# A change to a kernel

A Trainium2 kernel in Tile. Each change is traced through the code before it is run; then its result is given, and at the end why.

## The inputs

From the reference program:

~~~python
D_MODEL = 1024
BATCH = 1
SEQ = 1024
DEPTH = 1
DEC_BATCH = 8
DEC_SEQ = 8
PAST_LEN = 4096
PAGE_SIZE = 128
HEAD_DIM = 64
CONV_WIDTH = 3
A_WIDTH = D_MODEL // 4
B_HEADS = (3 * D_MODEL // 8) // HEAD_DIM
C_Q_HEADS = (3 * D_MODEL // 8) // HEAD_DIM
C_KV_HEADS = C_Q_HEADS // 3
B_WIDTH = B_HEADS * HEAD_DIM
C_WIDTH = C_Q_HEADS * HEAD_DIM
C_KV_WIDTH = C_KV_HEADS * HEAD_DIM
MIX_WIDTH = A_WIDTH + B_WIDTH + C_WIDTH
IN_WIDTH = 3 * A_WIDTH + 3 * B_WIDTH + C_WIDTH + 2 * C_KV_WIDTH
DILATIONS = ((128, 1), (512, 4), (2048, 16))
B_WINDOW_MAX = 2048
C_WINDOW = 128
BLOCK = 128
D_FF = -(-8 * D_MODEL // (3 * 256)) * 256
EPS = 1e-6
ATTN_SCALE = HEAD_DIM ** -0.5
kernel_name = "hybrid_conv_dilated_swa_decoder_step"
_drawn_inputs = setup_inputs
def setup_inputs(seed: int = 0) -> dict:
    key = jax.random.key(seed)
    ks = iter(jax.random.split(key, 32))
    nrm = lambda shape, scale=1.0: jax.random.normal(next(ks), shape, jnp.float32) * scale
    wb = min(B_WINDOW_MAX, PAST_LEN)
    wc = min(C_WINDOW, PAST_LEN)
    return {
        "x_prompt": nrm((BATCH, SEQ, D_MODEL)),
        "x_sample": nrm((DEC_BATCH, DEC_SEQ, D_MODEL)),
        "state_conv": nrm((DEPTH, DEC_BATCH, CONV_WIDTH - 1, A_WIDTH)),
        "cache_b_k": nrm((DEPTH, DEC_BATCH, wb, B_HEADS, HEAD_DIM)),
        "cache_b_v": nrm((DEPTH, DEC_BATCH, wb, B_HEADS, HEAD_DIM)),
        "cache_c_k": nrm((DEPTH, DEC_BATCH, wc, C_KV_HEADS, HEAD_DIM)),
        "cache_c_v": nrm((DEPTH, DEC_BATCH, wc, C_KV_HEADS, HEAD_DIM)),
        "c_prompt": nrm((BATCH, D_MODEL)),
        "c_sample": nrm((DEC_BATCH, D_MODEL)),
        "w_mod": nrm((DEPTH, D_MODEL, 6 * D_MODEL), 0.5 * D_MODEL ** -0.5),
        "b_mod": nrm((DEPTH, 6 * D_MODEL), 0.02),
        "norm_mix": 1.0 + nrm((DEPTH, D_MODEL), 0.02),
        "norm_ffn": 1.0 + nrm((DEPTH, D_MODEL), 0.02),
        "w_in": nrm((DEPTH, D_MODEL, IN_WIDTH), D_MODEL ** -0.5),
        "conv_w": nrm((DEPTH, CONV_WIDTH, A_WIDTH), CONV_WIDTH ** -0.5),
        "sinks": nrm((DEPTH, C_Q_HEADS)),
        "w_out": nrm((DEPTH, MIX_WIDTH, D_MODEL), MIX_WIDTH ** -0.5),
        "w_gate_up": nrm((DEPTH, D_MODEL, 2 * D_FF), D_MODEL ** -0.5),
        "w_down": nrm((DEPTH, D_FF, D_MODEL), D_FF ** -0.5),
        "norm_final": 1.0 + nrm((D_MODEL,), 0.02),
    }
def setup_inputs(seed=0):
    import zlib
    import numpy as np
    out = dict(_drawn_inputs(seed))
    spreads = {}
    factors = {'norm_ffn': 8.0, 'sinks': 8.0, 'norm_final': 2.833}
    for name, (base, spread) in spreads.items():
        noise = np.random.default_rng([zlib.crc32(name.encode()), seed]).standard_normal(out[name].shape)
        drawn = base * np.exp(spread * noise) if base else spread * noise
        out[name] = __import__('jax').numpy.asarray(drawn.astype(out[name].dtype))
    for name, factor in factors.items():
        out[name] = (out[name] * factor).astype(out[name].dtype)
    return out
~~~

## The kernel

This version passes the check below. Parts that the changes do not touch are left out, as marked.

~~~python
from contextlib import ExitStack
import numpy as np
import concourse.bass as bass
import concourse.tile as tile
from concourse import mybir
F32 = mybir.dt.float32
F32R = mybir.dt.float32r
AF = mybir.ActivationFunctionType
OP = mybir.AluOpType
PSUM = bass.MemoryType.PSUM
D = 1024
KC = 8
SEQ = 1024
NS = 64
T = SEQ + NS
DB = 8
DS = 8
WB = 2048
MRAW = 8
SXB = 2
ORDER0 = "m0 x0 w0 m1 x1 x2 x3 m2 x4 x5 x6 m3 x7 w1 m4 m5 m6 m7".split()
SQ_AFTER = ((0, 1), (2, 3), (4, 5), (6, 7), (), (), (), ())
RSTD_AFTER = 3
NWHOLE = 4
MSPB = 4
MSUBG = True
RSTD_P = 500
SMALL_G = False
HG = range(1, 8)
ADDE = "vvvvvvvv"
RAWB = 5
SPB = 4
HRAW = 6
HSP = 4
PTB = 3
NATK = 1000
NATV = 1000
POOLN = 5
MODN = (1,) * 12
MOD2 = 0
NPRE = 2
SUB1 = 2
SUB2 = 2
SUB3 = 1000
DFF = 2816
NFF = DFF // 128
EPS = 1e-6
BIG = 1.0e30
GRP = ((0, 364), (364, 362), (726, 362))
FF_GROUPS = ((0, 4), (4, 4), (8, 4), (12, 4), (16, 4), (20, 2))
def build(nc, tc, d):
    st = tc.tile_pool
    with st(name="const", bufs=1) as cst, st(name="rows", bufs=1) as rows, \
            st(name="act", bufs=1) as actp, st(name="stream", bufs=1) as stream, \
            st(name="psum", bufs=1, space=PSUM) as psum:
        _build(nc, tc, d, cst, rows, actp, stream, psum)
def _build(nc, tc, d, cst, rows, actp, stream, psum):
    V, S, G, PE, SP = nc.vector, nc.scalar, nc.gpsimd, nc.tensor, nc.sync
    state = {"n": 0, "copies": [], "sub": SUB1}
    start = ExitStack()
    stp = start.enter_context(tc.tile_pool(name="start", bufs=1))
    def ps_tile(tag):
        bufs = {"g": 3, "s": 2, "t": 2, "o": 1}[tag]
        return psum.tile([128, 512], F32, tag=tag, bufs=bufs, name="ps_" + tag)
    def row(name):
        return rows.tile([128, T], F32, tag="row", bufs=10, name=name)
    def act_tile():
        return actp.tile([128, 2, KC, 364], F32R, tag="act", bufs=3, name="act")
    def halves(raw, cols, pool, tag, bufs, sub):
        sp = pool.tile([128, 2, 512], F32R, tag=tag, bufs=bufs, name=tag)
        S.activation(sp[:, 0, :cols], raw[:, :cols], AF.Copy)
        sub.tensor_tensor(sp[:, 1, :cols], raw[:, :cols], sp[:, 0, :cols].bitcast(F32), op=OP.subtract)
        return sp
    def load(src, cols=512, pool=None, tag="wraw", bufs=RAWB):
        raw = (pool or stream).tile([128, 512], F32, tag=tag, bufs=bufs, name=tag)
        SP.dma_start(raw[:, :cols], src)
        return raw
    def split(src, sub=None):
        state["n"] += 1
        return halves(load(src), 512, stream, "wsp", SPB, sub or (G if state["n"] % state["sub"] == 0 else V))
    def next_copy(after):
        if state["copies"]:
            with tc.issue_after(after.ins):
                dst, src = state["copies"].pop(0)
                S.dma_start(dst, src)
# ... lines 86 to 95 left out
    cT = stp.tile([128, KC, 9], F32, name="cT")
    S.dma_start(cT, d["cT"])
    sel = cst.tile([18, 9], F32, name="sel")
    S.dma_start(sel, d["sel"])
    ident = cst.tile([128, 128], F32, name="ident")
# ... lines 101 to 103 left out
    def mod_load(t, pool, bufs, tag="mraw"):
        mraw[t] = [load(d["wmod"][t, q], 512, pool, tag, bufs) for q in range(4)]
    biasT = cst.tile([128, 48], F32, name="biasT")
    G.dma_start(biasT, d["bT"])
    gT = cst.tile([128, 24], F32, name="gT")
    G.dma_start(gT, d["gT"])
    convw = cst.tile([128, 2, 3], F32, name="convw")
    G.dma_start(convw, d["convw"])
    sinkB = cst.tile([128, 6], F32, name="sinkB")
    G.dma_start(sinkB, d["sinkB"])
    sinkS = cst.tile([128, 3], F32, name="sinkS")
    G.dma_start(sinkS, d["sinkS"])
    ones = cst.tile([128, 1], F32, name="ones")
# ... lines 117 to 121 left out
    MOD = cst.tile([128, 48, 9], F32, name="MOD")
    csil = stp.tile([128, KC, 9], F32, name="csil")
    S.activation(csil, cT, AF.Silu)
    csp = cst.tile([128, KC, 18], F32R, name="csp")
# ... lines 126 to 128 left out
    for n in ("kc", "vc", "qc0", "qc1", "qc2", "k0", "q0", "v0", "k1", "q1", "v1", "k2", "q2", "v2"):
        smp[n] = cst.tile([128, NS], F32, name="smp_" + n)
    mixS = cst.tile([128, 8, NS], F32, name="mixS")
    mixs = [mixS[:, i, :] for i in range(8)]
    def bc(ap):
        return ap.to_broadcast([128, DB, DS])
    def bi(ap):
        return ap.rearrange("p (b i) -> p b i", b=DB)
    def modb(blk):
        return MOD[:, blk, 1:9][:, :, None].to_broadcast([128, DB, DS])
    MOD_TILES = [(k, 8 + k) for k in range(8)] + [(16 + 2 * k, 17 + 2 * k) for k in range(4)] + \
                [(24 + k, 32 + k) for k in range(8)] + [(40 + 2 * k, 41 + 2 * k) for k in range(4)]
    MSUB = G if MSUBG else V
    def mod_tile(t, pool, sb, whole, sub, tag="msp", bank="g"):
        ps = ps_tile(bank)
        for q, raw in enumerate(mraw.pop(t)):
# ... lines 145 to 156 left out
    def mod_out(t, ps, m, ps2):
        ev = cst.tile([18, 256], F32, tag="modev", bufs=1, name="modev")
# ... lines 159 to 162 left out
        for j, blk in enumerate(MOD_TILES[t]):
# ... lines 164 to 168 left out
            else:
                V.tensor_scalar(MOD[:, blk, :], ps2[:, 256 + j * 16:265 + j * 16], biasT[:, blk:blk + 1], None,
                                op0=OP.add)
    def mm3(ps, sp, kcs, a, n, koff=0, first=True, last=True, acol=None):
        m = len(kcs)
        for j, (wk, ak) in enumerate(kcs):
            w_hi, w_lo = sp(0, wk), sp(1, wk)
            PE.matmul(ps[:, :n], lhsT=w_hi, rhs=a(0, ak), start=first and j == 0, stop=False)
            PE.matmul(ps[:, :n], lhsT=w_hi, rhs=a(1, ak), start=False, stop=False)
            PE.matmul(ps[:, :n], lhsT=w_lo, rhs=a(0, ak), start=False, stop=last and j == m - 1)
    def wsel(sp):
        w = sp.rearrange("p h (k c) -> p h k c", c=128)
        return lambda h, k: w[:, h, k, :]
    def asel(acts, g):
        n = GRP[g][1]
        return lambda h, k: acts[g][:, h, k, :n]
    def gemm(src, acts, gs, evac):
        pss = {g: ps_tile("g") for g in gs}
        for hf in range(2):
            w = split(src[hf])
            for g in gs:
                mm3(pss[g], wsel(w), [(k, hf * 4 + k) for k in range(4)], asel(acts, g), GRP[g][1],
                    first=(hf == 0), last=(hf == 1))
                if hf:
                    ins = evac(pss[g], g)
        return ins
    def inv_rms(pool, sums, n):
        v = pool.tile([128, n], F32, tag="ir_v", bufs=2, name="ir_v")
        y = pool.tile([128, n], F32, tag="ir_y", bufs=2, name="ir_y")
        t = pool.tile([128, n], F32, tag="ir_t", bufs=2, name="ir_t")
        V.tensor_scalar(v, sums, 1.0 / D, EPS, op0=OP.mult, op1=OP.add)
        S.activation(y, v, AF.Sqrt)
        V.reciprocal(y, y)
        V.tensor_mul(t, y, y)
        V.tensor_mul(t, t, v)
        V.tensor_scalar(t, t, -0.5, 1.5, op0=OP.mult, op1=OP.add)
        V.tensor_mul(y, y, t)
        return y
# ... lines 207 to 217 left out
    acc = stp.tile([128, 1152], F32, name="acc0")
    G.memset(acc[:, T:], 1.0)
    TX = T + 10
    gps = [[ps_tile("g") for _ in range(3)], [ps_tile("s"), ps_tile("s"), ps_tile("t")]]
    def square(k):
        if k == 0:
            S.activation(acc[:, :T], xr[0], AF.Square)
        else:
            sq = row("sq")
            S.activation(sq, xr[k], AF.Square)
            V.tensor_add(acc[:, :T], acc[:, :T], sq)
# ... lines 229 to 243 left out
    for k in range(KC):
        mod_tile(k, stp, MSPB, k < NWHOLE, MSUB, bank="o" if k % 2 else "t")
        r, s = xr[k], MOD[:, 8 + k, 0:1]
        sx = stp.tile([128, 2, TX], F32R, tag="sx", bufs=SXB, name="sx")
        ts = stp.tile([128, NS + 10], F32, tag="tsx", bufs=2, name="tsx")
# ... lines 249 to 266 left out
    for k in range(KC):
        r, s, t = xr[k], MOD[:, 8 + k, 0:1], MOD[:, k, 0:1]
        V.scalar_tensor_tensor(r[:, :SEQ], r[:, :SEQ], s, rrow[:, :SEQ], op0=OP.mult, op1=OP.mult)
        E = G if SMALL_G else V
# ... lines 271 to 281 left out
        for g, (c0, n) in enumerate(GRP):
# ... lines 283 to 286 left out
            else:
                S.activation(hi, r[:, c0:c0 + n], AF.Copy)
                G.tensor_tensor(lo, r[:, c0:c0 + n], hi.bitcast(F32), op=OP.subtract)
    def evac_plain(ps, g, r, s, scale=1.0):
        c0, n = GRP[g]
        m = min(n, SEQ - c0)
        ins = S.activation(r[:, c0:c0 + m], ps[:, :m], AF.Copy, scale=scale)
        if g == 2:
            ins = S.activation(s, ps[:, m:n], AF.Copy, scale=scale)
        return ins
    def proj(blk, evac):
        return gemm(d["w_in"][blk], h, range(3), evac)
    prow = {}
    prow_n = [0]
    mods = list(range(8, 24))
    def late_mod(n):
        for _ in range(min(n, len(mods))):
            t = mods.pop(0)
            mod_load(t, stream, RAWB, "wraw")
            state["n"] += 1
            mod_tile(t, stream, SPB, False, G if state["n"] % state["sub"] == 0 else V, "wsp")
    def proj_plain(blk, name):
        r = prow[name] = row("p_" + name)
        scale = -0.125 if name[0] == "q" else 1.0
        next_copy(proj(blk, lambda ps, g: evac_plain(ps, g, r, smp[name], scale)))
        late_mod(MODN[prow_n[0]])
        prow_n[0] += 1
    bias2 = cst.tile([128, 2, 9], F32, name="bias2")
# ... lines 315 to 317 left out
        for g, (c0, n) in enumerate(GRP):
# ... lines 319 to 326 left out
    mix = [None] * 8
    with tc.tile_pool(name="attn", bufs=1) as at:
        maskB = at.tile([128, SEQ], F32, name="maskB")
        SP.dma_start(maskB, d["maskB"])
        maskC = at.tile([128, 256], F32, name="maskC")
        SP.dma_start(maskC, d["maskC"])
        def kv_stacks(kn, vn):
            kr, vr = prow[kn], prow[vn]
            KH = []
            KL = at.tile([128, SEQ], F32R, tag="KL", bufs=1, name="KL")
            for hd in range(2):
                kh = at.tile([128, SEQ], F32R, tag="KH", bufs=2, name="KH")
                o = 64 * hd
                S.activation(kh[o:o + 64, :], kr[o:o + 64, :SEQ], AF.Copy)
                G.dma_start(kh[64 - o:128 - o, :], kh[o:o + 64, :])
                G.tensor_tensor(KL[o:o + 64, :], kr[o:o + 64, :SEQ], kh[o:o + 64, :].bitcast(F32),
                                op=OP.subtract)
                KH.append(kh)
            Vt = at.tile([128, 8, 2, 2, 64], F32R, tag="V", bufs=1, name="Vt")
            for q in range(2):
                ps = ps_tile("t")
                for k in range(4):
                    PE.transpose(ps[:, k * 128:(k + 1) * 128], vr[:, (q * 4 + k) * 128:(q * 4 + k + 1) * 128],
                                 ident)
                pv = ps.rearrange("p (k h d) -> p k h d", k=4, h=2)
                S.activation(Vt[:, q * 4:q * 4 + 4, :, 0, :], pv, AF.Copy)
                V.tensor_tensor(Vt[:, q * 4:q * 4 + 4, :, 1, :], pv,
                                Vt[:, q * 4:q * 4 + 4, :, 0, :].bitcast(F32), op=OP.subtract)
            return KH, KL, Vt
        def attend(qn, stacks, mixrow, sinks=None):
# ... lines 357 to 359 left out
            for hd in range(2):
                o = 64 * hd
                for j in range(4):
                    QS = at.tile([128, 256], F32R, tag="QS", bufs=3, name="QS")
# ... lines 364 to 367 left out
                    P = []
                    for qi in range(2):
# ... lines 370 to 372 left out
                        Sb = at.tile([128, 1024], F32, tag="S", bufs=3, name="Sb")
                        st = at.tile([128, 8], F32, tag="st", bufs=4, name="st")
# ... lines 375 to 416 left out
                    for ch in chunks:
# ... lines 418 to 425 left out
                        PT = at.tile([128, 2, 512], F32R, tag="PT", bufs=3, name="PT")
# ... lines 427 to 436 left out
                    tmp = at.tile([64, 256], F32, tag="fold", bufs=2, name="fold")
# ... lines 438 to 440 left out
        SP.dma_start(d["cv_p"], prow["vc"][:, SEQ - 128:SEQ])
        SP.dma_start(d["kc_n"], smp["kc"])
        SP.dma_start(d["vc_n"], smp["vc"])
        stacks = kv_stacks("kc", "vc")
        for j in range(3):
            proj_plain(2 + j, f"qc{j}")
            mix[5 + j] = row(f"mixC{j}")
            attend(f"qc{j}", stacks, mix[5 + j], [sinkB[:, j:j + 1], sinkB[:, 3 + j:4 + j]])
        for p in range(3):
            for x, nm in enumerate(("k", "q", "v")):
                proj_plain(5 + 3 * p + x, f"{nm}{p}")
            SP.dma_start(d["bk_p"][p], prow[f"k{p}"][:, :SEQ])
            SP.dma_start(d["bv_p"][p], prow[f"v{p}"][:, :SEQ])
            SP.dma_start(d["bk_n"][p], smp[f"k{p}"])
            SP.dma_start(d["bv_n"][p], smp[f"v{p}"])
            stacks = kv_stacks(f"k{p}", f"v{p}")
            mix[2 + p] = row(f"mixB{p}")
            attend(f"q{p}", stacks, mix[2 + p])
    def conv_group():
        for a in range(2):
            u, cv = row("u"), row("cv")
            ext = cst.tile([128, DB, 10], F32, tag="ext", bufs=1, name="ext")
            SP.dma_start(ext[:, :, 0:2], d["convs"][a])
            proj(14 + 3 * a, lambda ps, g: S.activation(u[:, GRP[g][0]:GRP[g][0] + GRP[g][1]],
                                                        ps[:, :GRP[g][1]], AF.Copy))
            def ev_x(ps, g):
                c0, n = GRP[g]
                return V.tensor_tensor(u[:, c0:c0 + n], u[:, c0:c0 + n], ps[:, :n], op=OP.mult)
            proj(15 + 3 * a, ev_x)
            V.tensor_copy(ext[:, :, 2:10], bi(u[:, SEQ:]))
            w = [convw[:, a, i:i + 1] for i in range(3)]
            V.tensor_scalar(cv[:, :SEQ], u[:, :SEQ], w[2], None, op0=OP.mult)
            V.scalar_tensor_tensor(cv[:, 1:SEQ], u[:, 0:SEQ - 1], w[1], cv[:, 1:SEQ], op0=OP.mult, op1=OP.add)
            V.scalar_tensor_tensor(cv[:, 2:SEQ], u[:, 0:SEQ - 2], w[0], cv[:, 2:SEQ], op0=OP.mult, op1=OP.add)
            cs = bi(cv[:, SEQ:])
            V.tensor_scalar(cs, ext[:, :, 2:10], w[2], None, op0=OP.mult)
            V.scalar_tensor_tensor(cs, ext[:, :, 1:9], w[1], cs, op0=OP.mult, op1=OP.add)
            V.scalar_tensor_tensor(cs, ext[:, :, 0:8], w[0], cs, op0=OP.mult, op1=OP.add)
            SP.dma_start(d["conv_p"][a], u[:, SEQ - 2:SEQ])
            SP.dma_start(d["conv_s"][a], ext[:, :, 8:10])
            mix[a] = cv
            def ev_g(ps, g):
                c0, n = GRP[g]
                m = min(n, SEQ - c0)
                ins = V.tensor_tensor(cv[:, c0:c0 + m], cv[:, c0:c0 + m], ps[:, :m], op=OP.mult)
                if g == 2:
                    ins = V.tensor_tensor(mixs[a], cv[:, SEQ:], ps[:, m:n], op=OP.mult)
                return ins
            proj(16 + 3 * a, ev_g)
    ORDER = range(KC)
    mx, x1 = [], []
    def split_mix():
        mx.extend(act_tile() for _ in range(3))
        for g, (c0, n) in enumerate(GRP):
            m = min(n, SEQ - c0)
            for k in ORDER:
                S.activation(mx[g][:, 0, k, :m], mix[k][:, c0:c0 + m], AF.Copy)
                V.tensor_tensor(mx[g][:, 1, k, :m], mix[k][:, c0:c0 + m], mx[g][:, 0, k, :m].bitcast(F32),
                                op=OP.subtract)
        for k in range(KC):
            r = row(f"x1_{k}")
            SP.dma_start(r, d["xT"][k])
            x1.append(r)
    state["sub"] = SUB2
    samp = ExitStack()
    sm = samp.enter_context(tc.tile_pool(name="samp", bufs=1))
    SM = sm.tile([128, 1424], F32, name="SM")
    SP.dma_start(SM[64:128, :], d["maskS"])
    bm = sm.tile([64, 8, DB], F32, name="bm")
    SP.dma_start(bm, d["bm"])
    foldI = sm.tile([96, 48], F32, name="foldI")
    SP.dma_start(foldI, d["foldI"])
    QZ = [sm.tile([128, 576], F32R, name=f"QZ{i}") for i in range(2)]
    for q in QZ:
        G.memset(q.bitcast(F32), 0.0)
    def new_values(names):
        w = 128 * len(names)
        vn = sm.tile([NS, 2, w], F32R, name="vn_" + names[0])
        ps = ps_tile("t")
        for x, nme in enumerate(names):
            PE.transpose(ps[:NS, x * 128:(x + 1) * 128], smp[nme], ident)
        S.activation(vn[:, 0, :], ps[:NS, :w], AF.Copy)
        V.tensor_tensor(vn[:, 1, :], ps[:NS, :w], vn[:, 0, :].bitcast(F32), op=OP.subtract)
        return vn
    def lo_eng():
        state["n"] += 1
        return G if state["n"] % POOLN == 0 else V
    def pt_tile():
        return sm.tile([128, 1056], F32R, tag="PTs", bufs=PTB, name="PTs")
    def stream_parts(parts, sp=None, whole=False):
        raw = sm.tile([128, 512], F32, tag="hraw", bufs=HRAW, name="hraw")
# ... lines 532 to 538 left out
        if sp is None:
            sp = sm.tile([128, 2, 512], F32R, tag="hsp", bufs=HSP, name="hsp")
# ... lines 541 to 543 left out
    def native(n):
        state["nat"] = state.get("nat", 0) + 1
        return state["nat"] % n == 0
    def products(ps, lhsT, rhs, first, last):
        m = rhs.shape[1]
        for hl in range(m):
            PE.matmul(ps, lhsT=lhsT if m == 2 else lhsT.bitcast(F32), rhs=rhs[:, hl], start=first and hl == 0,
                      stop=last and hl == m - 1)
    KNS = {}
    for n in ("kc", "k0", "k1", "k2"):
        KNS[n] = sm.tile([128, 2, NS], F32R, name="KN_" + n)
        S.activation(KNS[n][:, 0, :], smp[n], AF.Copy)
        G.tensor_tensor(KNS[n][:, 1, :], smp[n], KNS[n][:, 0, :].bitcast(F32), op=OP.subtract)
    def spread_q(combos):
        state["q"] = state.get("q", 0) + 1
        Q = QZ[state["q"] % 2]
# ... lines 560 to 575 left out
    def score(ps, c, w, q, x, rhs):
        products(ps[:, c:c + w], q(x), rhs, x == 0, x == 3)
    def mins(ps, n, dst, mask, init, out):
        V.tensor_tensor(dst, ps[64:128, :n], mask, op=OP.add)
        V.tensor_tensor_reduce(dst, ps[0:64, :n], dst, scale=1.0, scalar=init, op0=OP.add, op1=OP.min,
                               accum_out=out)
    def probs(c0, nk, st, m, bmi, place, sink=None):
# ... lines 583 to 588 left out
        S.activation(Sb, Sb, AF.Exp, scale=-1.0, bias=m, accum_out=st[:, 3:4])
        V.reciprocal(st[:, 4:5], st[:, 3:4])
        V.tensor_scalar(Sb[:, :n], Sb[:, :n], st[:, 4:5], None, op0=OP.mult)
        px = sm.tile([64, DB, DS], F32, tag="px", bufs=1, name="px")
# ... lines 593 to 611 left out
    def fold_out(ob, b, fcol, base):
        n = len(fcol)
        pb = ps_tile("t")
        for x in range(n):
            for p in range(3):
                c = (p * n + x) * 16
                PE.matmul(pb[:, c:c + 16], lhsT=ob[:, fcol[x][p]:fcol[x][p] + 128],
                          rhs=foldI[:, p * 16:p * 16 + 16], start=True, stop=True)
        pbv = pb[:, :48 * n].rearrange("p (c b x) -> p c b x", c=3, b=n)
        for hd in range(2):
            o = 64 * hd
            dst = mixS[o:o + 64, base:base + 3, b * 8:b * 8 + 8 * n].rearrange("p c (b x) -> p c b x", b=n)
            V.tensor_copy(dst, pbv[o:o + 64, :, :, hd * 8:hd * 8 + 8])
    def new_st():
        return sm.tile([64, 8], F32, tag="stb", bufs=2, name="stb")
    vnc, vnb = new_values(["vc"]), new_values(["v0", "v1", "v2"])
    def sample_c(bh):
        bs = slice(bh * 4, bh * 4 + 4)
        ksp = pt_tile()[:, :1024].rearrange("p (h c) -> p h c", h=2)
        stream_parts([(d["cck"][:, bs], 512, 4)], ksp)
        vsp = pt_tile()[:, :1024].rearrange("p (h c) -> p h c", h=2)
        stream_parts([(d["ccv"][:, bs], 512, 4)], vsp)
        PC = pt_tile()
        pk = PC[:, 0:384].rearrange("p (b x) -> p b x", b=4)
        pn = PC[:NS, 384:768].rearrange("p (b x) -> p b x", b=4)
        for j in range(3):
            q = spread_q([(f"qc{j}", bh * 4 + x) for x in range(4)])
            ps = ps_tile("s")
            for x in range(4):
                score(ps, 0, 128, q, x, ksp[:, :, x * 128:(x + 1) * 128])
            for x in range(4):
                b = bh * 4 + x
                score(ps, 128, 8, q, x, KNS["kc"][:, :, b * 8:b * 8 + 8])
            st = new_st()
            c0 = 144 * j
            mins(ps, 136, SM[0:64, c0:c0 + 136], SM[64:128, 1288:1424], sinkS[:64, j:j + 1], st[:, 2:3])
            def dest(np_, kt, k, half, j=j):
                t = pn if np_ == NS else pk
                return t[:, None, :, half * 48 + j * 16:half * 48 + j * 16 + 16]
            probs(c0, 128, st, st[:, 2:3], 6 + bh, [(0, 64, dest)], sinkS[:64, j:j + 1])
        po = ps_tile("o")
        for x in range(4):
            for i, (lhsT, rhs) in enumerate(((pk[:, x, :], vsp[:, :, x * 128:(x + 1) * 128]), (pn[:, x, :], vnc))):
                for hl in range(2):
                    PE.matmul(po[:96, x * 128:(x + 1) * 128], lhsT=lhsT, rhs=rhs[:, hl],
                              start=(i == 0 and hl == 0), stop=(i == 1 and hl == 1))
        ob = sm.tile([96, 512], F32, tag="ob", bufs=1, name="ob")
        S.activation(ob, po[:96], AF.Copy)
        fold_out(ob, bh * 4, [(x * 128,) * 3 for x in range(4)], 5)
    COMBOS = [(p, b) for b in range(DB) for p in range(3)]
    PTB_ = {}
    def sample_s(g):
        cs = COMBOS[4 * g:4 * g + 4]
        q = spread_q([(f"q{p}", b) for p, b in cs])
        st = new_st()
        for seg in range(3):
            ps = ps_tile("s")
            n = 512 if seg < 2 else 264
            if seg < 2:
                for x, (p, b) in enumerate(cs):
                    sp = stream_parts([(d["bk0"][p, :, b, seg * 512:seg * 512 + 512], 512, 0)], whole=native(NATK))
                    score(ps, 0, 512, q, x, sp)
            else:
                for x0 in (0, 2):
                    sp = stream_parts([(d["bk1"][p, :, b, 768:1024], 256, 0) for p, b in cs[x0:x0 + 2]],
                                      whole=native(NATK))
                    for x in (x0, x0 + 1):
                        score(ps, 0, 256, q, x, sp[:, :, (x - x0) * 256:(x - x0) * 256 + 256])
                for x, (p, b) in enumerate(cs):
                    score(ps, 256, 8, q, x, KNS[f"k{p}"][:, :, b * 8:b * 8 + 8])
            sl = slice(seg * 512, seg * 512 + n)
            mins(ps, n, SM[0:64, sl], SM[64:128, sl], st[:, seg - 1:seg] if seg else 3.0e38, st[:, seg:seg + 1])
        place = []
        for x, (p, b) in enumerate(cs):
            if b not in PTB_:
                PTB_[b] = pt_tile().rearrange("p (k x) -> p k x", k=11)
            if place and place[-1][3] == b:
                place[-1][1] += 16
            else:
                place.append([x * 16, 16, p, b])
        def dest(p, b, nr):
            return lambda np_, kt, k, half: PTB_[b][:np_, kt:kt + k, half * 48 + p * 16:half * 48 + p * 16 + nr]
        probs(0, 1280, st, st[:, 2:3], g, [(r0, nr, dest(p, b, nr)) for r0, nr, p, b in place])
    def sample_v(b):
        PT = PTB_[b]
        po = ps_tile("o")
        for kt in range(11):
            if kt < 10:
                sp = stream_parts([(d["bv0"][b, kt * 128:(kt + 1) * 128, :] if kt < 8 else
                                    d["bv1"][b, 768 + (kt - 8) * 128:896 + (kt - 8) * 128, :], 384, 0)],
                                  whole=native(NATV))
                products(po[:96, :384], PT[:, kt, :], sp[:, :, :384], kt == 0, False)
            else:
                products(po[:96, :384], PT[:NS, 10, :], vnb, False, True)
        ob = sm.tile([96, 512], F32, tag="ob", bufs=1, name="ob")
        S.activation(ob[:, :384], po[:96, :384], AF.Copy)
        fold_out(ob, b, [(0, 128, 256)], 2)
    sample_c(0)
    sample_c(1)
    for g in range(6):
        sample_s(g)
        for b in range(DB):
            if g >= 1 and 4 * (g - 1) < 3 * b + 3 <= 4 * g:
                sample_v(b)
    sample_v(6)
    sample_v(7)
    conv_group()
    split_mix()
    late_mod(MOD2)
    def w_out(gs):
        for m in range(KC):
            gemm(d["w_out"][m], mx, gs, lambda ps, g: add_gated(m, g, ps, 16))
    tsp = cst
    def add_gated(m, g, ps, gate):
        c0, n = GRP[g]
        k = min(n, SEQ - c0)
        ins = V.scalar_tensor_tensor(x1[m][:, c0:c0 + k], ps[:, :k], MOD[:, gate + m, 0:1],
                                     x1[m][:, c0:c0 + k], op0=OP.mult, op1=OP.add)
        if g == 2:
            t = tsp.tile([128, NS], F32, tag="ts", bufs=2, name="ts")
            V.tensor_tensor(bi(t), bi(ps[:, k:n]), modb(gate + m), op=OP.mult)
            ins = V.tensor_tensor(x1[m][:, SEQ:], x1[m][:, SEQ:], t, op=OP.add)
        return ins
    scratch = {}
    def tmp():
        if "ff" in scratch:
            return scratch["ff"].tile([128, 364], F32, tag="tmp", bufs=4, name="tmp")
        scratch["i"] = i = (scratch.get("i", 0) + 1) % 3
        return scratch["rows"][0][:, 384:748] if i == 0 else scratch["rows"][1][:, 364 * (i - 1):364 * i]
    def acc_tile():
        if "ff" in scratch:
            return scratch["ff"].tile([128, 384], F32, tag="acc", bufs=2, name="acc")
        return scratch["rows"][0][:, :384]
    def rstd(g):
        c0, n = GRP[g]
        acc = acc_tile()
        G.memset(acc[:, n:], 1.0)
        S.activation(acc[:, :n], x1[0][:, c0:c0 + n], AF.Square)
        for k in range(1, KC):
            sq = tmp()
            S.activation(sq[:, :n], x1[k][:, c0:c0 + n], AF.Square)
            G.tensor_add(acc[:, :n], acc[:, :n], sq[:, :n])
        ps = ps_tile("t" if "ff" in scratch else "g")
        for t in range(3):
            PE.matmul(ps[:, t:t + 1], lhsT=acc[:, t * 128:(t + 1) * 128], rhs=ones, start=True, stop=True)
        y = inv_rms(cst, ps[:, :3], 3)
        r = ps_tile("s" if "ff" in scratch else "g")
        for t in range(3):
            PE.matmul(r[:, t * 128:(t + 1) * 128], lhsT=y[:, t:t + 1].to_broadcast([128, 128]), rhs=ident,
                      start=True, stop=True)
        return r
    h2 = [None] * 3
    def second_norm(g):
        c0, n = GRP[g]
        m = min(n, SEQ - c0)
        r = rstd(g)
        h2[g] = act_tile()
        for k in range(KC):
            t = tmp()
            V.tensor_mul(t[:, :n], x1[k][:, c0:c0 + n], r[:, :n])
            V.tensor_scalar(t[:, :m], t[:, :m], MOD[:, 32 + k, 0:1], MOD[:, 24 + k, 0:1],
                            op0=OP.mult, op1=OP.add)
            if g == 2:
                V.tensor_tensor(bi(t[:, m:n]), bi(t[:, m:n]), modb(32 + k), op=OP.mult)
                V.tensor_tensor(bi(t[:, m:n]), bi(t[:, m:n]), modb(24 + k), op=OP.add)
            S.activation(h2[g][:, 0, k, :n], t[:, :n], AF.Copy)
            G.tensor_tensor(h2[g][:, 1, k, :n], t[:, :n], h2[g][:, 0, k, :n].bitcast(F32),
                            op=OP.subtract)
    w_out((0, 1))
    scratch["rows"] = [row("sn0"), row("sn1")]
    second_norm(0)
    second_norm(1)
    late_mod(16)
    samp.close()
    m2 = SEQ - GRP[2][0]
    for k in ORDER:
        n = GRP[2][1]
        S.activation(mx[2][:, 0, k, m2:n], mixs[k], AF.Copy)
        V.tensor_tensor(mx[2][:, 1, k, m2:n], mixs[k], mx[2][:, 0, k, m2:n].bitcast(F32), op=OP.subtract)
    with tc.tile_pool(name="ffn", bufs=1) as ff:
        scratch["ff"] = ff
        state["sub"] = SUB3
        w_out((2,))
        second_norm(2)
        def gate_up(f, u, hh, gs):
            def ev_gate(ps, g):
                c0, n = GRP[g]
                return S.activation(u[:, c0:c0 + n], ps[:, :n], AF.Silu)
            def ev_up(ps, g):
                c0, n = GRP[g]
                V.tensor_tensor(u[:, c0:c0 + n], u[:, c0:c0 + n], ps[:, :n], op=OP.mult)
                S.activation(hh[:, 0, c0:c0 + n], u[:, c0:c0 + n], AF.Copy)
                V.tensor_tensor(hh[:, 1, c0:c0 + n], u[:, c0:c0 + n], hh[:, 0, c0:c0 + n].bitcast(F32),
                                op=OP.subtract)
            ins = gemm(d["w_gu"][f, 0], h2, gs, ev_gate)
            next_copy(ins)
            next_copy(ins) if f < 8 else None
            gemm(d["w_gu"][f, 1], h2, gs, ev_up)
        def hid_tile():
            return ff.tile([128, 2, T], F32R, tag="hid", bufs=5, name="hid")
        first = [(row("u_ff"), hid_tile()) for _ in range(NPRE)]
        for f, (u, hh) in enumerate(first):
            gate_up(f, u, hh, (0, 1))
        for f0, nf in FF_GROUPS:
            last = f0 + nf == NFF
            hid = []
            for f in range(f0, f0 + nf):
                if f < NPRE:
                    u, hh = first[f]
                    gate_up(f, u, hh, (2,))
                else:
                    u, hh = row("u_ff"), hid_tile()
                    gate_up(f, u, hh, range(3))
                hid.append(hh)
            def down(w, m, g):
                c0, n = GRP[g]
                ps = ps_tile("g")
                mm3(ps, w, [(k, k) for k in range(nf)], lambda hl, k: hid[k][:, hl, c0:c0 + n], n)
                add_gated(m, g, ps, 40)
            if not last:
                for m in range(KC):
                    w = wsel(split(d["w_dn"][f0 // 4, m]))
                    for g in range(3):
                        down(w, m, g)
            else:
                ws = [wsel(split(d["w_dl"][q])) for q in range(4)]
                for g, (c0, n) in enumerate(GRP):
                    for m in range(KC):
                        down(lambda hl, k: ws[m // 2](hl, (m % 2) * 2 + k), m, g)
                    r = rstd(g)
                    for k in range(KC):
                        V.scalar_tensor_tensor(x1[k][:, c0:c0 + n], x1[k][:, c0:c0 + n], gT[:, 16 + k:17 + k],
                                               r[:, :n], op0=OP.mult, op1=OP.mult)
                        (SP if k % 2 else S).dma_start(d["yT"][k][:, c0:c0 + n], x1[k][:, c0:c0 + n])
def _w_blocks(w, cols):
    return np.stack([w[:, c].reshape(2, 4, 128, 128).transpose(0, 2, 1, 3).reshape(2, 128, 512) for c in cols])
def _c_head_cols(base):
    return [np.concatenate([base + 64 * j + np.arange(64), base + 64 * (3 + j) + np.arange(64)]) for j in range(3)]
# ... lines 850 to 879 left out
def _chunks(v, n):
    return v.reshape(n, 128).T
def _mod_blocks():
    return [(k, 8 + k) for k in range(8)] + [(16 + 2 * k, 17 + 2 * k) for k in range(4)] + \
        [(24 + k, 32 + k) for k in range(8)] + [(40 + 2 * k, 41 + 2 * k) for k in range(4)]
def kernel(**inputs):
# ... lines 886 to 897 left out
    w_out = a["w_out"][0][perm]
# ... lines 899 to 908 left out
        xT=np.concatenate([a["x_prompt"][0].T, a["x_sample"].reshape(64, 1024).T], axis=1).reshape(8, 128, T),
        cT=np.concatenate([a["c_prompt"], a["c_sample"]], axis=0).T.reshape(8, 128, 9).transpose(1, 0, 2),
        bT=_chunks(a["b_mod"][0], 48),
        gT=np.concatenate([_chunks(a[n].reshape(-1), 8) for n in ("norm_mix", "norm_ffn", "norm_final")], axis=1),
# ... lines 913 to 918 left out
        w_out=_w_blocks(w_out, [128 * m + ar for m in range(8)]),
        w_gu=np.stack([_w_blocks(gu, [128 * f + ar, DFF + 128 * f + ar]) for f in range(NFF)]),
        w_dn=dn[:2560].reshape(5, 4, 128, 8, 128).transpose(0, 3, 2, 1, 4).reshape(5, 8, 128, 512),
        w_dl=dn[2560:].reshape(2, 128, 4, 2, 128).transpose(2, 1, 3, 0, 4).reshape(4, 128, 512),
# ... lines 923 to 934 left out
    for k, v in arrays.items():
        d[k] = nc.dram_tensor("in_" + k, v.shape, mybir.dt.from_np(v.dtype), kind="ExternalInput").ap()
    for k, s in outs.items():
        d[k] = nc.dram_tensor("out_" + k, s, F32, kind="ExternalOutput").ap()
# ... lines 939 to 946 left out
    def prompt(t, hds):
        return t.reshape(hds * 64, -1).T.reshape(1, 1, -1, hds, 64)
    def new(t, hds):
        return t.reshape(hds * 64, 8, 8).transpose(1, 2, 0).reshape(8, 8, hds * 64)
    def window(av, bvv, n):
        bvv = np.concatenate([bvv, n[:, None]], axis=1)
        return np.stack([av, bvv], axis=2).reshape(1, 8, 2048, 6, 64)
# ... lines 954 to 960 left out
    return tuple(np.ascontiguousarray(t) for t in res)
~~~

## The check

Each version is built for the chip and then run in the instruction-level simulator with its race detector on. The run must end, and the outputs must be finite and agree with the reference within bounds. A version can fail by a data race, a semaphore race, a deadlock, NaN or inf, wrong values, a read of memory that it has not written, or a refusal by the build. The simulator fills memory that was never written with NaN and refuses most reads of bytes that still belong to an earlier tile. Tile gives a tile its slot at its first write; tiles of one tag take their slots in the order in which the code first writes them, while other ready work may be reordered; a deadlock over slots is found when the kernel is built. The race detector takes semaphore waits and drains, with what follows from them, as order. Queue order serves between TensorE's matmuls and transposes, except in the row-tile case below; on another engine it does not order a compute instruction's write after an earlier compute instruction's read, whatever the distance. It also counts as data races, when nothing orders them, two engines on one PSUM bank and 32-partition quadrant, reads included; two matmuls from different row tiles of one tiling mode into one bank and quadrant; and two Pool instructions in which different Q7 cores both read or both write the same 16 partitions, the cores being counted from each operand's start partition. A wait on an engine's compute instruction covers its earlier compute instructions. Most reads of SBUF or PSUM bytes last written under another tensor's name are refused, padding included.

## Change 1, to the kernel above

~~~diff
--- before.py
+++ after.py
@@ -39,6 +39,10 @@
 MODN = (1,) * 12
 MOD2 = 0
 NPRE = 2
+UB = 1
+NEARLY = 1
+SILU = True
+MERGE = (0,) * 16
 SUB1 = 2
 SUB2 = 2
 SUB3 = 1000
@@ -456,17 +460,19 @@
             stacks = kv_stacks(f"k{p}", f"v{p}")
             mix[2 + p] = row(f"mixB{p}")
             attend(f"q{p}", stacks, mix[2 + p])
-    def conv_group():
+    def conv_steps():
         for a in range(2):
             u, cv = row("u"), row("cv")
             ext = cst.tile([128, DB, 10], F32, tag="ext", bufs=1, name="ext")
             SP.dma_start(ext[:, :, 0:2], d["convs"][a])
             proj(14 + 3 * a, lambda ps, g: S.activation(u[:, GRP[g][0]:GRP[g][0] + GRP[g][1]],
                                                         ps[:, :GRP[g][1]], AF.Copy))
+            yield
             def ev_x(ps, g):
                 c0, n = GRP[g]
                 return V.tensor_tensor(u[:, c0:c0 + n], u[:, c0:c0 + n], ps[:, :n], op=OP.mult)
             proj(15 + 3 * a, ev_x)
+            yield
             V.tensor_copy(ext[:, :, 2:10], bi(u[:, SEQ:]))
             w = [convw[:, a, i:i + 1] for i in range(3)]
             V.tensor_scalar(cv[:, :SEQ], u[:, :SEQ], w[2], None, op0=OP.mult)
@@ -487,20 +493,18 @@
                     ins = V.tensor_tensor(mixs[a], cv[:, SEQ:], ps[:, m:n], op=OP.mult)
                 return ins
             proj(16 + 3 * a, ev_g)
-    ORDER = range(KC)
-    mx, x1 = [], []
-    def split_mix():
-        mx.extend(act_tile() for _ in range(3))
-        for g, (c0, n) in enumerate(GRP):
-            m = min(n, SEQ - c0)
-            for k in ORDER:
-                S.activation(mx[g][:, 0, k, :m], mix[k][:, c0:c0 + m], AF.Copy)
-                V.tensor_tensor(mx[g][:, 1, k, :m], mix[k][:, c0:c0 + m], mx[g][:, 0, k, :m].bitcast(F32),
-                                op=OP.subtract)
+            yield
+    mx, x1 = {}, {}
+    def split_mix(g, dst):
+        c0, n = GRP[g]
+        m = min(n, SEQ - c0)
         for k in range(KC):
-            r = row(f"x1_{k}")
-            SP.dma_start(r, d["xT"][k])
-            x1.append(r)
+            S.activation(dst[:, 0, k, :m], mix[k][:, c0:c0 + m], AF.Copy)
+            V.tensor_tensor(dst[:, 1, k, :m], mix[k][:, c0:c0 + m], dst[:, 0, k, :m].bitcast(F32), op=OP.subtract)
+            if m < n:
+                S.activation(dst[:, 0, k, m:n], mixs[k], AF.Copy)
+                V.tensor_tensor(dst[:, 1, k, m:n], mixs[k], dst[:, 0, k, m:n].bitcast(F32), op=OP.subtract)
+            SP.dma_start(mix[k][:, c0:c0 + n], d["xT"][k][:, c0:c0 + n])
     state["sub"] = SUB2
     samp = ExitStack()
     sm = samp.enter_context(tc.tile_pool(name="samp", bufs=1))
@@ -706,21 +710,22 @@
         ob = sm.tile([96, 512], F32, tag="ob", bufs=1, name="ob")
         S.activation(ob[:, :384], po[:96, :384], AF.Copy)
         fold_out(ob, b, [(0, 128, 256)], 2)
-    sample_c(0)
-    sample_c(1)
-    for g in range(6):
-        sample_s(g)
-        for b in range(DB):
-            if g >= 1 and 4 * (g - 1) < 3 * b + 3 <= 4 * g:
-                sample_v(b)
-    sample_v(6)
-    sample_v(7)
-    conv_group()
-    split_mix()
-    late_mod(MOD2)
-    def w_out(gs):
-        for m in range(KC):
-            gemm(d["w_out"][m], mx, gs, lambda ps, g: add_gated(m, g, ps, 16))
+    def sample_steps():
+        for bh in range(2):
+            sample_c(bh)
+            yield
+        for g in range(6):
+            sample_s(g)
+            yield
+            for b in range(DB):
+                if g >= 1 and 4 * (g - 1) < 3 * b + 3 <= 4 * g:
+                    sample_v(b)
+                    yield
+        for b in (6, 7):
+            sample_v(b)
+            yield
+    def w_out(m, gs):
+        gemm(d["w_out"][m], mx, gs, lambda ps, g: add_gated(m, g, ps, 16))
     tsp = cst
     def add_gated(m, g, ps, gate):
         c0, n = GRP[g]
@@ -777,72 +782,133 @@
             S.activation(h2[g][:, 0, k, :n], t[:, :n], AF.Copy)
             G.tensor_tensor(h2[g][:, 1, k, :n], t[:, :n], h2[g][:, 0, k, :n].bitcast(F32),
                             op=OP.subtract)
-    w_out((0, 1))
-    scratch["rows"] = [row("sn0"), row("sn1")]
-    second_norm(0)
-    second_norm(1)
+    def gate_up(f, u, hh, gs, silu=True):
+        def ev_gate(ps, g):
+            c0, n = GRP[g]
+            if silu:
+                return S.activation(u[:, c0:c0 + n], ps[:, :n], AF.Silu)
+            S.activation(u[:, c0:c0 + n], ps[:, :n], AF.Tanh, scale=0.5)
+            return V.scalar_tensor_tensor(u[:, c0:c0 + n], u[:, c0:c0 + n], 1.0, ps[:, :n], op0=OP.add, op1=OP.mult)
+        def ev_up(ps, g):
+            c0, n = GRP[g]
+            if silu:
+                ins = V.tensor_tensor(u[:, c0:c0 + n], u[:, c0:c0 + n], ps[:, :n], op=OP.mult)
+            else:
+                ins = V.scalar_tensor_tensor(u[:, c0:c0 + n], u[:, c0:c0 + n], 0.5, ps[:, :n], op0=OP.mult, op1=OP.mult)
+            if hh is not None:
+                split_hid(u, hh, c0, n)
+            return ins
+        ins = gemm(d["w_gu"][f, 0], h2, gs, ev_gate)
+        if f not in copied:
+            copied.add(f)
+            next_copy(ins)
+            next_copy(ins) if f < 8 else None
+        gemm(d["w_gu"][f, 1], h2, gs, ev_up)
+    copied = set()
+    def split_hid(u, hh, c0, n):
+        S.activation(hh[:, 0, c0:c0 + n], u[:, c0:c0 + n], AF.Copy)
+        V.tensor_tensor(hh[:, 1, c0:c0 + n], u[:, c0:c0 + n], hh[:, 0, c0:c0 + n].bitcast(F32), op=OP.subtract)
+    def down(w, m, g, hid):
+        c0, n = GRP[g]
+        ps = ps_tile("g")
+        mm3(ps, w, [(k, k) for k in range(len(hid))], lambda hl, k: hid[k][:, hl, c0:c0 + n], n)
+        add_gated(m, g, ps, 40)
+    def down_all(f0, hid, gs):
+        for m in range(KC):
+            w = wsel(split(d["w_dn"][f0 // 4, m]))
+            for g in gs:
+                down(w, m, g, hid)
+    def down_m(f0, hid, gs, m):
+        w = wsel(split(d["w_dn"][f0 // 4, m]))
+        for g in gs:
+            down(w, m, g, hid)
+    def ahead_steps():
+        yield from conv_steps()
+        for g in range(2):
+            mx[g] = act_tile()
+            split_mix(g, mx[g])
+            x1.update(enumerate(mix))
+            yield
+        hidA = act_tile()
+        for m in range(KC):
+            w_out(m, (0, 1))
+            yield
+        scratch["rows"] = [row("sn0"), row("sn1")]
+        second_norm(0)
+        yield
+        second_norm(1)
+        yield
+        flat = hidA.rearrange("p h k c -> p (h k c)")
+        hid = [flat[:, f * 1452:f * 1452 + 1452].rearrange("p (h c) -> p h c", h=2)
+               for f in range(4)]
+        for f0, nf in FF_GROUPS[:NEARLY]:
+            for f in range(nf):
+                gate_up(f0 + f, row("u_ff"), hid[f], (0, 1), silu=SILU)
+                late_mod(1)
+                yield
+            for m in range(KC):
+                down_m(f0, hid, (0, 1), m)
+                yield
+    ahead = ahead_steps()
+    for n, _ in enumerate(sample_steps()):
+        for _ in range(MERGE[n]):
+            next(ahead, None)
+    for _ in ahead:
+        pass
     late_mod(16)
     samp.close()
-    m2 = SEQ - GRP[2][0]
-    for k in ORDER:
-        n = GRP[2][1]
-        S.activation(mx[2][:, 0, k, m2:n], mixs[k], AF.Copy)
-        V.tensor_tensor(mx[2][:, 1, k, m2:n], mixs[k], mx[2][:, 0, k, m2:n].bitcast(F32), op=OP.subtract)
+    FE = FF_GROUPS[NEARLY][0]
+    with tc.tile_pool(name="mid", bufs=1) as mid:
+        scratch["ff"] = mid
+        state["sub"] = SUB3
+        mx[2] = mid.tile([128, 2, KC, 364], F32R, name="mx2")
+        split_mix(2, mx[2])
+        for m in range(KC):
+            w_out(m, (2,))
+        second_norm(2)
+        first = [row("u_ff") for _ in range(NPRE)]
+        for f, u in enumerate(first):
+            gate_up(FE + f, u, None, (0, 1))
     with tc.tile_pool(name="ffn", bufs=1) as ff:
         scratch["ff"] = ff
-        state["sub"] = SUB3
-        w_out((2,))
-        second_norm(2)
-        def gate_up(f, u, hh, gs):
-            def ev_gate(ps, g):
-                c0, n = GRP[g]
-                return S.activation(u[:, c0:c0 + n], ps[:, :n], AF.Silu)
-            def ev_up(ps, g):
-                c0, n = GRP[g]
-                V.tensor_tensor(u[:, c0:c0 + n], u[:, c0:c0 + n], ps[:, :n], op=OP.mult)
-                S.activation(hh[:, 0, c0:c0 + n], u[:, c0:c0 + n], AF.Copy)
-                V.tensor_tensor(hh[:, 1, c0:c0 + n], u[:, c0:c0 + n], hh[:, 0, c0:c0 + n].bitcast(F32),
-                                op=OP.subtract)
-            ins = gemm(d["w_gu"][f, 0], h2, gs, ev_gate)
-            next_copy(ins)
-            next_copy(ins) if f < 8 else None
-            gemm(d["w_gu"][f, 1], h2, gs, ev_up)
         def hid_tile():
             return ff.tile([128, 2, T], F32R, tag="hid", bufs=5, name="hid")
-        first = [(row("u_ff"), hid_tile()) for _ in range(NPRE)]
-        for f, (u, hh) in enumerate(first):
-            gate_up(f, u, hh, (0, 1))
-        for f0, nf in FF_GROUPS:
-            last = f0 + nf == NFF
+        def u_tile():
+            return ff.tile([128, T], F32, tag="u", bufs=UB, name="u")
+        early = []
+        for u in first:
+            hh = hid_tile()
+            split_hid(u, hh, 0, GRP[2][0])
+            early.append((u, hh))
+        for f0, nf in FF_GROUPS[:NEARLY]:
+            hid = []
+            for f in range(nf):
+                hh = hid_tile()
+                gate_up(f0 + f, u_tile(), hh, (2,))
+                hid.append(hh)
+            down_all(f0, hid, (2,))
+        for f0, nf in FF_GROUPS[NEARLY:]:
             hid = []
             for f in range(f0, f0 + nf):
-                if f < NPRE:
-                    u, hh = first[f]
+                if f < FE + NPRE:
+                    u, hh = early[f - FE]
                     gate_up(f, u, hh, (2,))
                 else:
-                    u, hh = row("u_ff"), hid_tile()
+                    u, hh = u_tile(), hid_tile()
                     gate_up(f, u, hh, range(3))
                 hid.append(hh)
-            def down(w, m, g):
-                c0, n = GRP[g]
-                ps = ps_tile("g")
-                mm3(ps, w, [(k, k) for k in range(nf)], lambda hl, k: hid[k][:, hl, c0:c0 + n], n)
-                add_gated(m, g, ps, 40)
-            if not last:
+            if f0 + nf < NFF:
+                down_all(f0, hid, range(3))
+                continue
+            ws = [wsel(split(d["w_dl"][q])) for q in range(4)]
+            for g, (c0, n) in enumerate(GRP):
                 for m in range(KC):
-                    w = wsel(split(d["w_dn"][f0 // 4, m]))
-                    for g in range(3):
-                        down(w, m, g)
-            else:
-                ws = [wsel(split(d["w_dl"][q])) for q in range(4)]
-                for g, (c0, n) in enumerate(GRP):
-                    for m in range(KC):
-                        down(lambda hl, k: ws[m // 2](hl, (m % 2) * 2 + k), m, g)
-                    r = rstd(g)
-                    for k in range(KC):
-                        V.scalar_tensor_tensor(x1[k][:, c0:c0 + n], x1[k][:, c0:c0 + n], gT[:, 16 + k:17 + k],
-                                               r[:, :n], op0=OP.mult, op1=OP.mult)
-                        (SP if k % 2 else S).dma_start(d["yT"][k][:, c0:c0 + n], x1[k][:, c0:c0 + n])
+                    down(lambda hl, k: ws[m // 2](hl, (m % 2) * 2 + k), m, g, hid)
+                r = rstd(g)
+                for k in range(KC):
+                    V.scalar_tensor_tensor(x1[k][:, c0:c0 + n], x1[k][:, c0:c0 + n], gT[:, 16 + k:17 + k],
+                                           r[:, :n], op0=OP.mult, op1=OP.mult)
+                    (SP if k % 2 else S).dma_start(d["yT"][k][:, c0:c0 + n], x1[k][:, c0:c0 + n])
 def _w_blocks(w, cols):
     return np.stack([w[:, c].reshape(2, 4, 128, 128).transpose(0, 2, 1, 3).reshape(2, 128, 512) for c in cols])
 def _c_head_cols(base):
~~~

### Trace

1. Hunks in order.
 - Constants `UB = 1`, `NEARLY = 1`, `SILU = True`, `MERGE = (0,) * 16` are added.
 - `conv_group` becomes the generator `conv_steps`, with the same tiles (rows `u`, `cv`; const tag `ext`) and a yield after each projection.
 - `split_mix(g, dst)` works per group, takes the sample columns from `mixs`, and reloads `xT` into the mix rows themselves. `mx` and `x1` become dicts, and the eight `x1_k` rows go away.
 - The sample calls become `sample_steps`; `w_out(m, gs)` takes one block.
 - `gate_up`, `down` and `split_hid` move out of the pool block. `ahead_steps` runs conv, split, w_out, norms and FF group 0 on columns 0 to 725, with its hidden halves in an `act` tile `hidA`.
 - A new pool `mid` holds `mx2` and the third group's work. Pool `ffn` gets tag `u` (bufs 1) and keeps `hid` at 5 bufs, with a new loop over groups.

2. Generators. `sample_steps` yields 2 times for `sample_c`, 6 for `sample_s`, 6 for `sample_v` inside the loop (3b+3 = 3, 6, 9, 12, 15, 18 are at most 20) and 2 at the end, 16 in all. `MERGE[n]` is indexed from 0 to 15 and is always 0. So every ahead step is emitted after the last sample step by `for _ in ahead: pass`. No index runs over, and the order is sample, then conv, as before.

3. Does the reload into the mix rows lose mix data? `split_mix(0, ...)` reads `mix[k][:, 0:364]` twice, then `SP.dma_start(mix[k][:, c0:c0 + n], d["xT"][k][:, c0:c0 + n])` writes the same columns. Tile orders this write after both reads. Group 1 handles columns 364 to 725, and group 2 handles 726 to 1087 later, in `mid`. Between them `add_gated` runs for groups 0 and 1 only, touching `x1[m][:, c0:c0 + k]` below column 726, so `mix[k][:, 726:1024]` stays intact until `split_mix(2, mx[2])`. Columns 1024 to 1087 of the mix rows get `xT` from that same DMA before `add_gated` with g == 2 reads them. For `mixs`, `mixs[0]` and `mixs[1]` come from `ev_g`, the others from `fold_out`, all earlier. The names match as well, since writer and reader use one tile.

4. Row tag, 10 bufs. In conv there are six mix rows 2 to 7 plus `u`, `cv`, `u`, `cv`, which makes 10. Afterwards the eight mix rows stay as `x1`, and `sn0`, `sn1` take the two slots that the `u` rows gave up. The last use of `sn0` and `sn1` is in `second_norm(1)`. The four `u_ff` rows of the ahead part then rotate through those two slots, each dying in its `split_hid`. The two `first` rows in `mid` take them after that. The peak is 10, so this tag has no cycle.

5. Act tag, 3 bufs: is `hidA` a fourth live tile? It is created before `w_out`, but its first write is in `gate_up`, after the norms. The order of first writes is therefore mx[0], mx[1], h2[0], h2[1], hidA, h2[2]. The projection tiles die with conv. mx[0] and mx[1] die after `w_out(7, (0, 1))`. So h2[0] takes the third slot, and h2[1] and hidA take the slots of mx. hidA dies in `down_m` at m = 7, before `second_norm(2)` writes h2[2]. Three slots are enough.
 The view: `flat` has 2*8*364 = 5824 elements. Four pieces of 1452 end at 5808, each 2 by 726, and the columns used end at 726. In bounds.

6. Modulation order. Twelve `proj_plain` calls (3 plus 9) consume tiles 8 to 19. The four `late_mod(1)` calls in the ahead loop consume 20 to 23, which hold blocks 40 to 47. The first reader of these is `add_gated(m, g, ps, 40)` in `down_m`, after all four. `late_mod(16)` then has nothing left. This closes.

7. Legality and space. The evacuations are the same ScalarE and VectorE instructions as before, each with one PSUM tensor input. `gate_up` with `hh` None skips `split_hid`, and `ins` is still returned. `ffn` now needs 5*8704 + 4352 + 4*1472 + 2*1536 = 56832 bytes, with slots padded to 32 bytes. The closed `samp` pool takes over 60000 bytes from the printed tiles alone (hsp 16384, PTs 12672, hraw 12288, SM 5696, QZ 4608, vn 4096, KN 2048, ob 2048, others), so `ffn` fits where `samp` stood. `mid` is smaller, at about 32 KB.

8. Hid tag, 5 bufs, by hand. In `ffn` the first loop runs `for u in first: hh = hid_tile(); split_hid(u, hh, 0, GRP[2][0])`, which writes two tiles, E0 and E1, for f = 4 and 5. Slots used: 2. When do they die? Their readers are the `down` matmuls of FF group 1, in the later loop `for f0, nf in FF_GROUPS[NEARLY:]`.
 Next comes `for f0, nf in FF_GROUPS[:NEARLY]`, that is (0, 4). f = 0 writes H0 (slot 3), f = 1 writes H1 (slot 4), f = 2 writes H2 (slot 5). f = 3 calls `hh = hid_tile()` and its `ev_up` writes H3, a sixth live tile.

9. Can one of the five be freed before H3 is written? H0, H1 and H2 are read by `down_all(f0, hid, (2,))`, which is emitted after all four `gate_up` calls. Each `mm3` there runs over `range(len(hid))`, which is 4, so every accumulation also reads H3. H0's last read is at m = 7, after matmuls that need H3. E0 and E1 are freed only after group 1's `down_all`, whose tiles for f = 6 and 7 are first written after H3 in code order and need slots of this same tag. So H3 waits for a slot, and every release of a slot waits for H3.

10. Could reordering help? Tiles of one tag take their slots in the code's order of first writes, and E0 and E1 come before H0. If the copies into E0 and E1 came late there would be room, but that order is fixed. The earlier version held 2 early tiles that were themselves f = 0 and 1 of group 0. Its peak there was 4, with a fifth tile for overlap, so the constant 5 agreed with that code. Here the early tiles belong to group 1 while group 0 still needs 4 of its own. Need 6, have 5.

11. The tag `u` with one buf: each `u_tile` dies in its own `split_hid` before the next is written, so it adds no cycle.

12. Weighing: rows, act views, modulation order, reloads and space all close. The hid tag needs six live tiles in five slots on every schedule, and the slot cycle shows at build time, ahead of any simulation. The unseen lines (`mod_tile`, `probs`, `stream_parts`) do not touch this tag. The forecast is a deadlock over slots.

Verdict before the run: it deadlocks (chance of passing: 3 in 100).

### Result

The version deadlocked.

~~~text
DeadlockException: Deadlock detected!
Tile acc_15209 (needed by I-15210, InstMemset from kernel.py::753) is waiting for a slot of tag 'acc' (without tag= or offset=, a tile's tag is its name) of pool 'ffn' (bufs=2); all of that tag's slots are held by acc_14941, acc_15063.
Tile wsp_10061 (needed by I-10062, InstActivation from kernel.py::75) is waiting for a slot of tag 'wsp' (without tag= or offset=, a tile's tag is its name) of pool 'stream' (bufs=4); all of that tag's slots are held by wsp_10017, wsp_10039, wsp_9973, wsp_9995.
Tile hid_9895 (needed by I-9969, InstActivation from kernel.py::809) is waiting for a slot of tag 'hid' (without tag= or offset=, a tile's tag is its name) of pool 'ffn' (bufs=5); all of that tag's slots are held by hid_9661, hid_9664, hid_9667, hid_9743, hid_9819.
Tile wraw_10165 (needed by I-10166, InstDMACopy from kernel.py::80) is waiting for a slot of tag 'wraw' (without tag= or offset=, a tile's tag is its name) of pool 'stream' (bufs=5); all of that tag's slots are held by wraw_10059, wraw_10081, wraw_10103, wraw_10125, wraw_10148.
Tile ps_g_10042 (needed by I-10043, InstMatmult from kernel.py::180) is waiting for a slot of tag 'g' of pool 'psum' (bufs=3); all of that tag's slots are held by ps_g_10020, ps_g_9976, ps_g_9998.
If the tiles on a line above must be live at the same time, raise bufs= for their tag or give some of them another tag.
  line 1005, in kernel: with tile.TileContext(nc, schedule_with_timeline_sim=True) as tc:
~~~

## Trying a fix

Steps 8 to 10 found this: `hid_9895` is H3; `hid_9661` and `hid_9664` are E0 and E1, and `hid_9667`, `hid_9743` and `hid_9819` are H0 to H2. The `early` copies belong after group 0's `down_all`; a sixth buffer costs 8704 bytes per partition.

~~~diff
--- before.py
+++ after.py
@@ -876,9 +876,4 @@
         def u_tile():
             return ff.tile([128, T], F32, tag="u", bufs=UB, name="u")
-        early = []
-        for u in first:
-            hh = hid_tile()
-            split_hid(u, hh, 0, GRP[2][0])
-            early.append((u, hh))
         for f0, nf in FF_GROUPS[:NEARLY]:
             hid = []
@@ -888,4 +883,9 @@
                 hid.append(hh)
             down_all(f0, hid, (2,))
+        early = []
+        for u in first:
+            hh = hid_tile()
+            split_hid(u, hh, 0, GRP[2][0])
+            early.append((u, hh))
         for f0, nf in FF_GROUPS[NEARLY:]:
             hid = []
~~~

H0 to H3 now take four slots, E0 the fifth, and E1 follows H0, whose readers need no early tile. `ffn` asks for no `row`, so ten still suffice. Space stays at 56832 bytes. The remaining risk is a second fault: `copied` lowers the FFN calls of `next_copy` from 34 to 30, and the length of `state["copies"]` is not printed. The odds still favour a pass. Chance of passing: 82 in 100.

The patched version passed the check.

The run confirms that moving the `early` block after the first group's `down_all` ends the deadlock and leaves outputs within bounds; the patched version was not run on a chip. It cures the fault. The `mid` products stay early; given up is the early split: E0 now follows the four tiles of group 0 in slot order, and E1 waits for one of their slots. Whether six buffers would have fitted was not tested.

## Why change 1 failed

The check states the rule that decides: tiles of one tag get slots in the code's order of first writes, so a tile waiting for a slot stays stuck if the release of every holder depends on that tile's own write, directly or through the order of slots. Before the change the two early tiles belonged to the first FF group itself, whose four tiles fit in `bufs=5`, and no other group's loop came between their first write and their last read.

On a chip. The build stops while the instructions are being ordered, so no program exists and nothing reaches a chip.

The trace in hindsight. Steps 8 to 10 decided it, and their count needed no left-out line. Step 10's remark that late copies into E0 and E1 would leave room is what the patched version uses: the order was fixed only by the code as written.

Data order and values in steps 3 and 6 were not reached in the failing version; the patched version ran them and passed. That the projection tiles of step 5 carry the `act` tag is not in the printed lines.

To carry over. When a change starts tiles of one group early and puts another group's loop between their first write and their last read, count the live tiles of that tag across both groups against `bufs`, in the code's order of first writes.
